# A change to a kernel

A Trainium2 kernel in Tile for eight cores. Each change is traced through the code before it is run; then its result is given, and at the end why.

## The inputs

From the reference program:

~~~python
D_MODEL = 1024
BATCH = 1
SEQ = 512
DEPTH = 2
HEAD_DIM = 64
BLOCK = 128
A_HEADS = 8
A_KV_HEADS = 2
WINDOW = 128
B_HEADS = 8
FOX_BIAS_INIT = 3.0
C_HEADS = 8
IDX_HEADS = 4
IDX_DIM = 64
DSA_TOPK_MAX = 256
D_HEADS = 8
MLA_Q_RANK = 256
MLA_KV_RANK = 128
MLA_NOPE = 64
MLA_ROPE = 32
MLA_V = 64
ROPE_THETA = 10000.0
N_EXPERTS = 16
N_GROUPS = 4
EXPERTS_PER_GROUP = N_EXPERTS // N_GROUPS
TOPK_GROUPS = 1
TOPK_EXPERTS = 2
D_FF_EXPERT = 512
LN_EPS = 1e-5
RMS_EPS = 1e-6
ALPHA = (2 * DEPTH) ** 0.25
BETA = (8 * DEPTH) ** -0.25
N_EVEN = (DEPTH + 1) // 2
N_ODD = DEPTH // 2
MIX_WIDTH = A_HEADS * HEAD_DIM + B_HEADS * HEAD_DIM
EVEN_SIZES = (A_HEADS * HEAD_DIM, A_KV_HEADS * HEAD_DIM, A_KV_HEADS * HEAD_DIM,
              B_HEADS * HEAD_DIM, B_HEADS * HEAD_DIM, B_HEADS * HEAD_DIM, B_HEADS)
EVEN_VALUE_SLOTS = (2, 5)
ODD_VALUE_SLOTS = (2,)
kernel_name = 'hybrid_swa_fox_dsa_mla_grouped_moe_deepnorm'
_drawn_inputs = setup_float32
def setup_float32(seed: int = 0) -> dict:
    key = jax.random.key(0)
    ks = jax.random.split(key, 20)
    nrm = lambda k, shape, scale: jax.random.normal(k, shape, jnp.float32) * scale
    even_in, odd_in = sum(EVEN_SIZES), sum(ODD_SIZES)
    ukv_scale = jnp.tile(jnp.concatenate([jnp.ones((MLA_NOPE,), jnp.float32),
                                          jnp.full((MLA_V,), BETA, jnp.float32)]), D_HEADS)
    return {
        'x': nrm(ks[0], (BATCH, SEQ, D_MODEL), 1.0),
        'even_w_in': nrm(ks[1], (N_EVEN, D_MODEL, even_in), D_MODEL ** -0.5) * _col_scale(EVEN_SIZES, EVEN_VALUE_SLOTS),
        'even_b_f': FOX_BIAS_INIT + nrm(ks[2], (N_EVEN, B_HEADS), 0.1),
        'even_sinks': nrm(ks[3], (N_EVEN, A_HEADS), 1.0),
        'odd_w_in': nrm(ks[4], (N_ODD, D_MODEL, odd_in), D_MODEL ** -0.5) * _col_scale(ODD_SIZES, ODD_VALUE_SLOTS),
        'odd_q_norm': 1.0 + nrm(ks[5], (N_ODD, MLA_Q_RANK), 0.02),
        'odd_kv_norm': 1.0 + nrm(ks[6], (N_ODD, MLA_KV_RANK), 0.02),
        'odd_w_uq': nrm(ks[7], (N_ODD, MLA_Q_RANK, D_HEADS * (MLA_NOPE + MLA_ROPE)), MLA_Q_RANK ** -0.5),
        'odd_w_ukv': nrm(ks[8], (N_ODD, MLA_KV_RANK, D_HEADS * (MLA_NOPE + MLA_V)), MLA_KV_RANK ** -0.5) * ukv_scale,
        'w_o': nrm(ks[9], (DEPTH, MIX_WIDTH, D_MODEL), MIX_WIDTH ** -0.5 * BETA),
        'ln_g': 1.0 + nrm(ks[10], (DEPTH, 2, D_MODEL), 0.02),
        'ln_b': nrm(ks[11], (DEPTH, 2, D_MODEL), 0.02),
        'router_w': nrm(ks[12], (D_MODEL, N_EXPERTS), D_MODEL ** -0.5),
        'router_b': nrm(ks[13], (N_EXPERTS,), 0.01),
        'moe_w_gate': nrm(ks[14], (DEPTH, N_EXPERTS, D_MODEL, D_FF_EXPERT), D_MODEL ** -0.5),
        'moe_w_up': nrm(ks[15], (DEPTH, N_EXPERTS, D_MODEL, D_FF_EXPERT), D_MODEL ** -0.5 * BETA),
        'moe_w_down': nrm(ks[16], (DEPTH, N_EXPERTS, D_FF_EXPERT, D_MODEL), D_FF_EXPERT ** -0.5 * BETA),
    }
def setup_float32(seed=0):
    import zlib
    import numpy as np
    out = dict(_drawn_inputs(seed))
    spreads = {}
    factors = {'even_b_f': 56.952,
     'even_sinks': 5.367,
     'odd_q_norm': 8.0,
     'odd_kv_norm': 8.0,
     'odd_w_uq': 2.9}
    for name, (base, spread) in spreads.items():
        noise = np.random.default_rng([zlib.crc32(name.encode()), seed]).standard_normal(out[name].shape)
        drawn = base * np.exp(spread * noise) if base else spread * noise
        out[name] = jnp.asarray(drawn.astype(out[name].dtype))
    for name, factor in factors.items():
        out[name] = (out[name] * factor).astype(out[name].dtype)
    return out
def setup_inputs():
    return {k: jnp.asarray(v).astype(jnp.bfloat16) for k, v in setup_float32(0).items()}
~~~

## The kernel

This version passes the check below. Parts that the changes do not touch are left out, as marked.

~~~python
import contextlib
import numpy as np
import ml_dtypes
from concourse import mybir
import concourse.bass as bass
A = mybir.ActivationFunctionType
O = mybir.AluOpType
X = mybir.AxisListType.X
bf = mybir.dt.bfloat16
f32 = mybir.dt.float32
i32 = mybir.dt.int32
# ... lines 12 to 17 stand in the diff
RG = [list(range(8))]
DBG = {}
def input_shard_spec():
    ax = ("core_a", "core_b", "hbm")
    return {
        "even_b_f": (None, ax),
# ... lines 24 to 28 left out
def _consts():
# ... lines 30 to 77 left out
    S = np.arange(512)
# ... lines 79 to 101 left out
def kernel(tc, ins, outs):
    nc = tc.nc
    V, S, G, PE, SP = nc.vector, nc.scalar, nc.gpsimd, nc.tensor, nc.sync
# ... lines 105 to 107 left out
    gpid = V.partition_id()
    with tc.sbuf_pool(name="sb", bufs=1) as sb:
        cur = [sb]
        cp = tc.psum_pool(name="ps", bufs=8)
        pp = [cp.__enter__()]
        def T(shape, dt, name, tag=None):
            return cur[0].tile(shape, dt, name=name, tag=tag or name)
        def G0(shape, dt, name, tag=None):
            return sb.tile(shape, dt, name=name, tag=tag or name)
        cnt = [0]
        def P(shape=(128, 512), dt=f32):
            cnt[0] += 1
            return pp[0].tile(list(shape), dt, name=f"ps{cnt[0]}", tag="bank")
# ... lines 121 to 123 left out
        def mm(o, l, r, s, e, **k):
            PE.matmul(o, l, r, start=s, stop=e, **k)
        evn = [0]
        def evac(o, i):
            evn[0] += 1
            if evn[0] % 2:
                V.tensor_copy(o, i)
            else:
                S.activation(o, i, A.Copy)
        def exch(dst, src, **kw):
            with tc.collective(replica_groups=RG, shared_outs=[dst], sems=1) as cc:
                (recv,) = cc.sems
                inc = cc.remote_dma_broadcast_einops(dst, src, remote_sem=recv, **kw)
                cc.wait_inc(recv, 16, acquire=[dst])
        chain = []
        def dep(inst, on, sync=True):
            tc.add_manual_dep(inst.ins, on.ins.name, mybir.DependencyInfo(
                mybir.DependencyClass.Sync if sync else mybir.DependencyClass.NoSync, mybir.DependencyReason.DATA), reason="pace")
        def bulk(o, i, after=None):
            ins_ = SP.dma_start(out=o, in_=i)
            if len(chain) >= 3:
                dep(ins_, chain[-3])
            if after is not None:
                dep(ins_, after)
            chain.append(ins_)
            return ins_
        def exch2(pairs, **kw):
            with tc.collective(replica_groups=RG, shared_outs=[d for d, _ in pairs], sems=len(pairs)) as cc:
                for (d, s_), sem in zip(pairs, cc.sems):
                    cc.remote_dma_broadcast_einops(d, s_, remote_sem=sem, **kw)
                for (d, s_), sem in zip(pairs, cc.sems):
                    cc.wait_inc(sem, 16, acquire=[d])
# ... lines 156 to 161 stand in the diff
            for i in range(n):
                ins_ = PE.matmul(p[:], wz[:, 0:128], wz[:], start=i == 0, stop=i == n - 1)
                first = first or ins_
                if i == 0 and after is not None:
                    dep(ins_, after)
            return first
# ... lines 168 to 173 left out
        for j in range(4):
            SP.dma_start(out=xs[:, j, :], in_=ins["x"][0, 128 * j:128 * j + 128, :])
        wl0 = p0.tile([128, 8, 385], bf, name="wl0")
        def wsl(lo, off, n):
            SP.dma_start(out=wl0[:, :, lo:lo + n],
                         in_=ins["even_w_in"][0, :, bass.ds(off, n)].rearrange("(a p) f -> p a f", p=128))
# ... lines 180 to 186 left out
        SP.dma_start(out=bfc[:, 0:1], in_=ins["even_b_f"][0:1, 0:1].broadcast_to([128, 1]))
        SP.dma_start(out=bfc[:, 1:2], in_=ins["even_sinks"][0:1, 0:1].broadcast_to([128, 1]))
# ... lines 189 to 191 left out
        SP.dma_start(out=am[:], in_=C["am"][bass.ds(pid, 1), :, :].rearrange("a p f -> (a p) f"))
# ... lines 193 to 197 left out
        for h in range(2):
            SP.dma_start(out=xo[64 * h:64 * h + 64, :], in_=ins["x"][0, bass.ds(pid * 64, 64), 512 * h:512 * h + 512])
        lng = T([128, 4, 512], bf, "lng")
        lnb = T([128, 4, 512], bf, "lnb")
        for h in range(2):
            sv = lambda a: a[:, :, 512 * h:512 * h + 512].rearrange("l i f -> (l i) f").unsqueeze(0).broadcast_to([64, 4, 512])
# ... lines 204 to 213 left out
        WG, WU, WD = [], [], []
# ... lines 215 to 218 left out
        def moe_pieces(l):
            wg, wu, wd = WG[l], WU[l], WD[l]
# ... lines 221 to 230 left out
        mp0 = moe_pieces(0)
        for o_, i_ in mp0[:2]:
            bulk(o_, i_)
        ident = cb[:, 0:128]
# ... lines 235 to 237 left out
        trid = cb[0:64, 1024:1152]
        onesd = cb[0:64, 1152:1280]
        iot = cb[:, 1280:1408]
# ... lines 241 to 256 left out
        for j in range(4):
            for q in range(2):
                pt = P((128, 512), bf)
# ... lines 260 to 398 left out
        def oproj(chunks, wo):
# ... lines 400 to 402 left out
            for i, (lh, wc) in enumerate(chunks):
                for h in range(2):
                    ins_ = PE.matmul(p[64 * h:64 * h + 64, :], lh, wo[:, wc, 512 * h:512 * h + 512], start=i == 0, stop=i == n - 1)
# ... lines 406 to 432 left out
        def lnout(v, rstd, gi, dst):
            return V.scalar_tensor_tensor(dst, v, rstd, lnb[:, gi, :], O.mult, O.add)
        def tr32(src, name):
            pt = P()
# ... lines 437 to 446 left out
        def gain(l, on):
            gsum = G0([128, 32], f32, f"gsum{l}")
            cg_ = G0([128, 8, 2], f32, f"cgb{l}")
            gb_ = G0([128, 8, 2, 16], f32, f"gw{l}")
            for i_, src in enumerate((lng, lnb)):
                pt = P((128, 512), bf)
                for c in range(4):
                    ti = PE.transpose(pt[:, 128 * c:128 * c + 128], src[:, 2 * l, 128 * c:128 * c + 128], ident)
                    dep(ti, on[0], False)
                dep(V.tensor_copy(cg_[:, :, i_].rearrange("p (h c) -> p h c", h=2), pt[:].rearrange("p (c h t) -> p h c t", c=4, h=2)[:, :, :, 0]), on[1], False)
            V.tensor_tensor(gb_[:], rwf[:].unsqueeze(2).broadcast_to([128, 8, 2, 16]), cg_[:].unsqueeze(3).broadcast_to([128, 8, 2, 16]), O.mult)
            V.reduce_sum(gsum[:], gb_[:].rearrange("p k a b -> p (a b) k"), axis=X)
            gw.append(gb_)
            return gsum
        def gain_sums(l, gsum, on):
            ps_ = P()
            dep(PE.matmul(ps_[:, 0:32], onesf, gsum[:], start=True, stop=True), on, False)
            sg_ = G0([128, 2, 16], f32, f"sgw{l}")
            V.tensor_copy(sg_[:].rearrange("p a b -> p (a b)"), ps_[:, 0:32])
            sgw.append(sg_)
        wmi = warm(3, mxi)
        gsum0 = gain(0, (wmi, mx0))
        class Router:
            def __init__(self, l):
                self.l = l
            def transposes(self, u, vi):
                pt = tr32(u, "r")
                self.xt = T([128, 4, 2, 64], f32, f"xrt{self.l}", tag="xrt")
                xfl = self.xt[:].rearrange("p c h t -> p (c h t)")
                for q in range(2):
                    V.tensor_copy(xfl[:, 256 * q:256 * q + 256], pt[:, 256 * q:256 * q + 256])
# ... lines 478 to 480 left out
                    for h in range(2):
                        mm(self.lg[64 * h:64 * h + 64, 0:16], self.xt[:, k % 4, k // 4, :], gw[self.l][:, k, 0, :], i == 0, i == 7)
            def finish(self, mean, rstd):
                l = self.l
                nz = T([128, 16], f32, f"nz{l}", tag="nz")
# ... lines 486 to 492 stand in the diff
            n = f"_{l}"
            def t16(nm, w=16, dt=f32):
                return T([128, w], dt, nm + n, tag=nm)
            aff = t16("aff")
            ai = V.tensor_scalar(aff[:], nz[:], 80.0, None, O.min)
            wmi = warm(10 if l else 7, ai)
            S.activation(aff[:], aff[:], A.Exp)
            V.tensor_scalar(aff[:], aff[:], 1.0, None, O.add)
            V.reciprocal(aff[:], aff[:])
            sel = t16("sel")
            V.tensor_tensor(sel[:], aff[:], rb[:], O.add)
            s2 = sel[:].rearrange("p (a b) -> p a b", b=2)
            hi = t16("hi", 8)
            ps2 = t16("ps2", 8)
            V.tensor_tensor(hi[:], s2[:, :, 0], s2[:, :, 1], O.max)
            V.tensor_tensor(ps2[:], s2[:, :, 0], s2[:, :, 1], O.add)
            h2 = hi[:].rearrange("p (a b) -> p a b", b=2)
            l2 = ps2[:].rearrange("p (a b) -> p a b", b=2)
            ta = t16("ta", 4)
            tb = t16("tb", 4)
            V.tensor_tensor(ta[:], h2[:, :, 0], h2[:, :, 1], O.add)
            V.tensor_tensor(tb[:], l2[:, :, 0], l2[:, :, 1], O.max)
            V.tensor_tensor(gsp[:, 0:4], ta[:], tb[:], O.max)
            V.reduce_max(mg[:, 0:1], gsp[:, 0:4], axis=X)
            gr = t16("gr", 8)
            V.match_replace(gr[:], mg[:], gsp[:], 1e30)
            V.scalar_tensor_tensor(sel[:].rearrange("p (a b) -> p a b", b=4), gr[:, 0:4].unsqueeze(2).broadcast_to([128, 4, 4]),
                                   -1e30, sel[:].rearrange("p (a b) -> p a b", b=4), O.add, O.add)
            mx = t16("mx", 8)
            V.max(mx[:], sel[:])
            V.memset(mx[:, 2:8], 3e38)
            em = t16("em")
            V.match_replace(em[:], mx[:], sel[:], 1e30)
            sm = t16("sm", 1)
            V.scalar_tensor_tensor(em[:], em[:], 1e29, aff[:], O.is_ge, O.mult, accum_out=sm[:])
            V.reciprocal(sm[:], sm[:])
            gt = t16("gt", 16, bf)
# ... lines 530 to 537 stand in the diff
                hook(gins)
            m = T([128, 16], bf, f"m{l}", tag="m")
            V.tensor_scalar(m[:], g2[:].rearrange("p e r -> p (e r)"), 0.0, None, O.is_gt)
            sc = t16("sc")
# ... lines 542 to 547 stand in the diff
            mm(pp[:, 0:16], onesd, mxx[0:64, :], False, True)
# ... lines 549 to 640 stand in the diff
                        V.tensor_scalar(Sb[:, 0, r, 64 * e:64 * e + 64], iot[:, 0:64], pos[:, k:k + 1], None, O.is_equal)
                        V.tensor_scalar(Sb[:, 1, r, 64 * e:64 * e + 64], iot[:, 0:64], pos[:, k:k + 1], g2h[:, k:k + 1], O.is_equal, O.mult)
                px = [P(), P()]
                for r in range(8):
                    for h in range(2):
                        mm(px[h][:], Sb[64 * h:64 * h + 64, 0, r, :], xe[64 * h:64 * h + 64, r, :], r == 0, r == 7)
                for h in range(2):
                    evac(xb2[:, 0, 4 * h:4 * h + 4, :].rearrange("p a b -> p (a b)"), px[h][:])
                for h in range(2):
                    pt_ = P((128, 512), bf)
                    for c in range(4):
                        PE.transpose(pt_[:, 128 * c:128 * c + 128], xb2[:, 0, 4 * h + c, :], ident)
                    evac(xb2[:, 1, 4 * h:4 * h + 4, :].rearrange("p a b -> p (a b)"), pt_[:])
                pgt, pup = P(), P()
                for dst, w in ((pgt, wg), (pup, wu)):
                    for k in range(8):
                        for e in range(2):
                            mm(dst[64 * e:64 * e + 64, :], xb2[:, 1, k, 64 * e:64 * e + 64], w[:, e, k, :], k == 0, k == 7)
                th = T([128, 512], f32, f"tho{l}", tag="th")
                S.activation(th[:], pgt[:], A.Tanh, scale=0.5)
                V.scalar_tensor_tensor(th[:], th[:], 1.0, pgt[:], O.add, O.mult)
                hb = T([128, 512], bf, f"hbo{l}", tag="hT0")
                V.tensor_tensor(hb[:], th[:], pup[:], O.mult)
                hT = T([128, 4, 128], bf, f"hTo{l}", tag="hT1")
                pt_ = P((128, 512), bf)
                for f in range(4):
                    PE.transpose(pt_[:, 128 * f:128 * f + 128], hb[:, 128 * f:128 * f + 128], ident)
                evac(hT[:].rearrange("p a b -> p (a b)"), pt_[:])
                y = T([128, 1024], bf, f"yo{l}", tag="y0")
                for h in range(2):
                    py = P()
                    for f in range(4):
                        for e in range(2):
                            mm(py[64 * e:64 * e + 64, :], hT[:, f, 64 * e:64 * e + 64], wd[:, e, f, 512 * h:512 * h + 512], f == 0, f == 3)
                    evac(y[:, 512 * h:512 * h + 512], py[:])
                ST = T([128, 8, 64], bf, f"STo{l}", tag="ST")
                pt_ = P((128, 512), bf)
                for r in range(8):
                    PE.transpose(pt_[:, 64 * r:64 * r + 64], Sb[0:64, 1, r, :], ident[0:64, 0:64])
                evac(ST[:].rearrange("p r t -> p (r t)"), pt_[:])
                for r in range(8):
# ... lines 682 to 709 stand in the diff
        pool1 = tc.sbuf_pool(name="sb1", bufs=1, reuse_waits="tile")
        pool1_t = cur[0] = pool1.__enter__()
        w1 = T([128, 8, 1380], bf, "w1")
        wuq = T([128, 2, 768], bf, "wuq")
# ... lines 714 to 730 stand in the diff
            small.append(SP.dma_start(out=gcb[:, 0:1], in_=ins["odd_kv_norm"][0:1, :].rearrange("o p -> p o")))
            for a in range(2):
                small.append(SP.dma_start(out=gcb[:, 1 + a:2 + a], in_=ins["odd_q_norm"][0:1, 128 * a:128 * a + 128].rearrange("o p -> p o")))
            small.append(SP.dma_start(out=rtk[:], in_=C["rt"][bass.ds(pid, 1), :, :].rearrange("a p f -> (a p) f")))
            small.append(SP.dma_start(out=mk[:], in_=C["mk"][bass.ds(pid, 1), :, :].rearrange("a p f -> (a p) f")))
# ... lines 736 to 749 stand in the diff
                S.activation(wrr[:, a, 1, :, 0:16], uqv[:, a, :, 80:96], A.Copy)
                S.activation(wrr[:, a, 1, :, 16:32], uqv[:, a, :, 64:80], A.Copy)
        cur[0] = sb
        p, fi = oproj([(mixR[:, r, :], r) for r in range(8)], wo0)
        for o_, i_ in mp0[2:5]:
            bulk(o_, i_, fi)
        gain_sums(0, gsum0, fi)
        x1 = T([128, 512], bf, "x1")
        x1f = T([128, 512], f32, "x1f")
        rt = Router(0)
        v0, mean0, rstd0 = lnorm(xo[:], p[:], 0, rt)
# ... lines 761 to 767 stand in the diff
        x2f = T([128, 512], f32, "x2f")
        v, _, rstd = lnorm(x1f[:], p[:], 1)
        lnout(v[:], rstd, 1, x2f[:])
        if DBG:
            V.tensor_copy(x2[:], x2f[:])
# ... lines 773 to 775 left out
        cp.__exit__(None, None, None)
# ... lines 777 to 784 left out
        wt[0] = psX.tile([128, 512], f32, name="wd", tag="wd")
        def L(nm):
            return psL.tile([128, 512], f32, name=nm, tag="lg")
        pt = L("ptm")
        for c in range(4):
            PE.transpose(pt[:, 128 * c:128 * c + 128], x2f[:, 128 * c:128 * c + 128], idf)
        xt = T([128, 4, 2, 64], bf, "x2t")
        xtl = T([128, 4, 2, 64], bf, "x2tl")
        a_, b_ = xt[:].rearrange("p c h t -> p (c h t)"), xtl[:].rearrange("p c h t -> p (c h t)")
        S.activation(a_[:, 0:256], pt[:, 0:256], A.Copy)
        V.tensor_copy(a_[:, 256:512], pt[:, 256:512])
        def xk(k):
            return xt[:, k % 4, k // 4, :]
        def xkk(k):
            return (xt if k < 8 else xtl)[:, k % 4, (k % 8) // 4, :]
        pk = P()
        for k in range(8):
            mm(pk[0:64, 0:64], w1[:, k, 512:576], xk(k), k == 0, k == 7)
            mm(pk[64:128, 0:64], w1[:, k, 896:960], xk(k), k == 0, k == 7)
        for k in range(8):
            mm(pk[0:64, 64:128], w1[:, k, 576:640], xk(k), k == 0, k == 7)
        kv1 = T([128, 2, 64], bf, "kv1")
        warm(1)
        G.memset(kv1[64:128, 1, :], 0.0)
        V.tensor_copy(kv1[:, 0, :], pk[:, 0:64])
# ... lines 810 to 816 stand in the diff
                mm(pqi[64:128, 64 * h:64 * h + 64], w1[:, k, 640 + 64 * h:704 + 64 * h], xk(k), k == 0, k == 7, skip_group_check=True)
        for k in range(8):
            for h in range(2):
                mm(pqi[64 * h:64 * h + 64, 256:258], xk(k), w1[:, k, 960 + h:964:2], k == 0, k == 7, skip_group_check=True)
        qiT = T([128, 256], bf, "qiT")
# ... lines 822 to 833 stand in the diff
            mm(psc[q][:], qiT[:, 128 * q:128 * q + 128], kAv[:, 0, :, :], True, True)
        for k in range(8, 16):
            lat_mm(k)
        sct0 = G0([128, 512], f32, "sct0", tag="y0")
        sct1 = G0([128, 512], f32, "sct1", tag="y1")
        rl = S.activation(sct1[:], psc[1][:], A.Relu)
        s0i = V.tensor_scalar(sct0[:], psc[0][:], 0.0, wi[:, 0:1], O.max, O.mult)
        V.scalar_tensor_tensor(sct0[:], sct1[:], wi[:, 1:2], sct0[:], O.mult, O.add)
        scs = G0([64, 512], f32, "scs", tag="th")
        V.tensor_tensor(scs[:], sct0[0:64, :], mk[0:64, :], O.add)
        sco = T([64, 512], bf, "sco")
        V.tensor_tensor(sco[:], scs[:], sct0[64:128, :], O.add)
        pq1 = L("pq1")
        for h in range(8):
            for k in range(8):
                mm(pq1[0:64, 64 * h:64 * h + 64], w1[:, k, 64 * h:64 * h + 64], xk(k), k == 0, k == 7, skip_group_check=True)
        sqj = T([128, 256], bf, "sqj")
        ss = T([128, 2], f32, "ss")
        dep(S.activation(sqj[0:64, 0:128], pkq[0:64, 0:128], A.Square, accum_out=ss[0:64, 0:1]), rl, False)
        S.activation(sqj[64:128, :], pkq[64:128, 0:256], A.Square, accum_out=ss[64:128, 0:1])
        ssi = V.tensor_scalar(ss[:, 1:2], ss[:, 0:1], cf[:, 490:491], cf[:, 491:492], O.mult, O.add)
        G.tensor_tensor(ss[:, 1:2], ss[:, 1:2], mhalf, O.pow)
        krf = T([64, 3, 32], f32, "krf")
        dep(ssi, s0i, False)
        krf_i = V.tensor_tensor(krf[:, 0, :], pkq[0:64, 128:160], rtk[:, 0:32], O.mult)
        dep(krf_i, s0i, False)
        krf_i = V.tensor_tensor(krf[:, 1, 0:16], pkq[0:64, 144:160], rtk[:, 32:48], O.mult)
        dep(krf_i, s0i, False)
        krf_i = V.tensor_tensor(krf[:, 1, 16:32], pkq[0:64, 128:144], rtk[:, 48:64], O.mult)
        dep(krf_i, s0i, False)
        kn = T([64, 256], f32, "kn")
        V.tensor_tensor(kn[:, 128:256].rearrange("p (a b) -> p a b", a=4), krf[:, 0, :].unsqueeze(1).broadcast_to([64, 4, 32]),
                        krf[:, 1, :].unsqueeze(1).broadcast_to([64, 4, 32]), O.add)
        S.activation(kn[:, 0:128], pkq[0:64, 0:128], A.Copy, scale=ss[0:64, 1:2])
        ptk = P()
        warm(3, rl)
        for i in range(2):
            PE.transpose(ptk[:, 64 * i:64 * i + 64], kn[:, 128 * i:128 * i + 128], idf[0:64, 0:64])
        kv2 = T([128, 4, 64], bf, "kv2")
        kvi = S.activation(kv2[:, 0, :], ptk[:, 0:64], A.Copy, scale=gcol[:, 0:1])
        S.activation(kv2[:, 1, :], ptk[:, 64:128], A.Copy)
# ... lines 875 to 945 left out
        for o_, i_ in moe_pieces(1):
# ... lines 947 to 950 left out
        def search():
# ... lines 952 to 963 left out
            ge = T([64, 1], f32, "gebit")
# ... lines 965 to 973 left out
            th = T([64, 1], f32, "thr")
# ... lines 975 to 985 left out
        PT = {"D": G0([128, 4, 4, 128], bf, "PTD", tag="Sl"), "C": G0([128, 4, 4, 128], bf, "PTC", tag="xg")}
# ... lines 987 to 996 left out
        def tr_(nm, e, m, pr):
# ... lines 998 to 1007 left out
            dst, src = PT[nm][:, :, pr, :], p2[:].rearrange("p (b c) -> p b c", b=4)
# ... lines 1009 to 1031 left out
        ukv = wukv[:].rearrange("p (h x) -> p h x", h=8)
        LD = [L(f"LD{i}") for i in range(4)]
        for pr in range(4):
# ... lines 1035 to 1038 left out
        for _ in range(10):
            next(sg)
        for pr in range(4):
            mkD(LD[pr], pr)
        for pr in range(4):
            d2i = mkD2(LD[pr], pr)
        for src, dst, f_, w_ in ((vct, vcs, 64, 64), (ckt, cks, 128, 128)):
            pt = P((128, 512), bf)
# ... lines 1047 to 1050 left out
        for pr in range(4):
# ... lines 1052 to 1066 left out
        for pr in range(4):
# ... lines 1068 to 1079 left out
        for pr in range(4):
# ... lines 1081 to 1084 left out
        for i in range(4):
            for h in range(2):
                pwi = PE.matmul(pw[64 * h:64 * h + 64, :], oD[:, i, :], wo1[:, 4 + i, 512 * h:512 * h + 512], start=i == 0, stop=False, skip_group_check=True)
                dep(pwi, c3i, False)
        dep(warm(2), pwi, False)
        em_ = []
        for pr in range(4):
            m = sm_max("C", LC[pr], pr)
            em_.append((sm_exp("C", LC[pr], m, pr), m))
        po = L("poC")
        def avC(pr):
            for b in range(4):
                for e in range(2):
                    mm(po[64 * e:64 * e + 64, 64 * pr:64 * pr + 64], vcs[:, b, :], PT["C"][:, b, pr, 64 * e:64 * e + 64], b == 0, b == 3, skip_group_check=True)
            V.tensor_copy(oC[:, pr, :], po[:, 64 * pr:64 * pr + 64])
        def opC(pr):
            for h in range(2):
                dep(PE.matmul(pw[64 * h:64 * h + 64, :], oC[:, pr, :], wo1[:, pr, 512 * h:512 * h + 512], start=False, stop=pr == 3, skip_group_check=True), pwi, False)
        for pr in range(4):
            ti = tr_("C", em_[pr][0], em_[pr][1], pr)
            if pr == 0:
                dep(warm(2), ti, False)
# ... lines 1107 to 1115 left out
        x3 = T([128, 512], bf, "x3")
        x3f = T([128, 512], f32, "x3f", tag="x1f")
        rt = Router(1)
        v2, mean2, rstd2 = lnorm(x2f[:], p[:], 2, rt)
        lnout(v2[:], rstd2, 2, x3[:])
        nz = rt.finish(mean2, rstd2)
        cg.__exit__(None, None, None)
        cl.__exit__(None, None, None)
        cx.__exit__(None, None, None)
        cw.__exit__(None, None, None)
        wt[0] = None
# ... lines 1127 to 1133 stand in the diff
        for q in range(2):
            V.scalar_tensor_tensor(x4[:, q, :], v[:, 256 * q:256 * q + 256], rstd, lnb[:, 3, 256 * q:256 * q + 256], O.mult, O.add)
        exch2([(fin[:, q, :, :], x4[:, q, :]) for q in range(2)], repeat="R p f -> S p R f")
        for q in range(2):
            for h in range(2):
                SP.dma_start(out=out[0, :, 512 * h + 256 * q:512 * h + 256 * q + 256].rearrange("(r t) f -> t r f", t=64), in_=fin[64 * h:64 * h + 64, q, :, :])
        pool1.__exit__(None, None, None)
        cp.__exit__(None, None, None)
~~~

## The check

Each version is built for the chip and then run in the instruction-level simulator with its race detector on. The run must end, and the outputs must be finite and agree with the reference within bounds. A version can fail by a data race, a semaphore race, a deadlock, NaN or inf, wrong values, a read of memory that it has not written, or a refusal by the build. The simulator fills memory that was never written with NaN and refuses most reads of bytes that still belong to an earlier tile. Tile gives a tile its slot at its first write; tiles of one tag take their slots in the order in which the code first writes them, while other ready work may be reordered; a deadlock over slots is found when the kernel is built. The race detector takes semaphore waits and drains, with what follows from them, as order. Queue order serves between TensorE's matmuls and transposes, except in the row-tile case below; on another engine it does not order a compute instruction's write after an earlier compute instruction's read, whatever the distance. It also counts as data races, when nothing orders them, two engines on one PSUM bank and 32-partition quadrant, reads included; two matmuls from different row tiles of one tiling mode into one bank and quadrant; and two Pool instructions in which different Q7 cores both read or both write the same 16 partitions, the cores being counted from each operand's start partition. A wait on an engine's compute instruction covers its earlier compute instructions. Most reads of SBUF or PSUM bytes last written under another tensor's name are refused, padding included.

## Change 1, to the kernel above

~~~diff
--- before.py
+++ after.py
@@ -12,6 +12,7 @@
 u32 = mybir.dt.uint32
 BF = ml_dtypes.bfloat16
 CAP = 104
+ROWS = 32
 NEG = -1e30
 BIG = 2.0 ** 100
 ALPHA = 4.0 ** 0.25
@@ -156,6 +157,8 @@
         wz = T([128, 512], bf, "wz")
         V.memset(wz[:], 0.0)
         wt = [None]
+        pre = T([128, 2], bf, "pre")
+        V.tensor_copy(pre[:], wz[:, bass.ds(gpid * 2, 2)])
         def warm(n, after=None):
             p = wt[0] or P()
             first = None
@@ -486,7 +489,7 @@
                 V.scalar_tensor_tensor(nz[:], sgw[l][:, 0, :], mean, self.lg[:, 0:16], O.mult, O.subtract)
                 V.scalar_tensor_tensor(nz[:], nz[:], rstd, sgw[l][:, 1, :], O.mult, O.subtract)
                 return nz
-        def moe(l, xb, nz, later, hook=None, prep=None):
+        def moe(l, xb, nz, later, xres, hook=None, hook2=None):
             wg, wu, wd = WG[l], WU[l], WD[l]
             xe = T([128, 8, 512], bf, f"xe{l}", tag="xe")
             exch(xe[:], xb[:], repeat="R p f -> S p R f")
@@ -530,8 +533,7 @@
             gti = V.tensor_scalar(gt[:], em[:], sm[:], None, O.mult)
             ge = T([128, 8, 16], bf, f"ge{l}", tag="ge")
             exch(ge[:], gt[:], repeat="R p f -> S p R f")
-            if l == 0:
-                gain_sums(1, gain(1, (wmi, gti)), wmi)
+            later()
             g2 = T([128, 2, 8], bf, f"g2{l}", tag="g2")
             gins = V.tensor_copy(g2[:].rearrange("p e r -> p r e"), ge[:, :, bass.ds(gpid * 2, 2)])
             if hook:
@@ -542,6 +544,15 @@
             V.tensor_tensor_scan(sc[:], rsm, m[:], 0.0, O.mult, O.add)
             mxx = T([128, 16], bf, f"mxx{l}", tag="mxx")
             V.tensor_tensor(mxx[:], sc[:], m[:], O.subtract)
+            uu = T([128, 16], bf, f"uu{l}", tag="uu")
+            gm = T([128, 8, 2], bf, f"gm{l}", tag="gm")
+            G.tensor_scalar(gm[:].rearrange("p s e -> p (s e)"), gt[:], 0.0, None, O.is_gt)
+            G.tensor_tensor(uu[:, 8:16], gm[:, :, 0], gm[:, :, 1], O.max)
+            MU = T([64, 192], bf, f"MU{l}", tag="MU")
+            G.tensor_scalar(MU[:, 0:128], ge[0:64, :, :].rearrange("p r e -> p (r e)"), 0.0, None, O.is_gt)
+            G.tensor_tensor(uu[:, 0:8], m[:, 0:8], m[:, 8:16], O.max)
+            mv = MU[:, 0:128].rearrange("p (x e) -> p x e", e=2)
+            G.tensor_tensor(MU[:, 128:192], mv[:, :, 0], mv[:, :, 1], O.max)
             warm(1, gins)
             pp = P()
             mm(pp[:, 0:16], trid, m[0:64, :], True, False)
@@ -549,92 +560,10 @@
             pos = t16("pos")
             V.tensor_scalar(pos[:], m[:], -4096.0, 4096.0, O.mult, O.add)
             V.tensor_tensor(pos[:], pos[:], pp[:, 0:16], O.add)
-            scb = T([128, 2], bf, f"scb{l}", tag="scb")
-            V.tensor_copy(scb[:], sc[:, 7:16:8])
-            pn = P()
-            mm(pn[0:1, 0:2], onesd[:, 0:1], scb[0:64, :], True, True)
             warm(2)
-            ci = T([1, 4], i32, f"ci{l}", tag="ci")
-            V.tensor_copy(ci[:, 0:2], pn[0:1, 0:2])
-            V.tensor_tensor(ci[:, 2:3], ci[:, 0:1], ci[:, 1:2], O.max)
-            part = T([128, 2, 8, 256], bf, f"part{l}", tag="part")
-            lastp = [None]
-            def chunk(j):
-                nn = f"{l}_{j}"
-                Sl = T([128, 8, 2 * CAP], bf, "Sl" + nn, tag="Sl")
-                xg = T([128, 8, 2 * CAP], bf, "xg" + nn, tag="xg")
-                pb = [[P(), P()], [P(), P()]]
-                for r in range(8):
-                    for e in range(2):
-                        k = 8 * e + r
-                        V.tensor_scalar(Sl[:, r, CAP * e:CAP * e + CAP], iot[:, 0:CAP], pos[:, k:k + 1], None, O.is_equal)
-                    for c in range(4):
-                        for h in range(2):
-                            mm(pb[c // 2][h][:, 2 * CAP * (c % 2):2 * CAP * (c % 2) + 2 * CAP], xe[64 * h:64 * h + 64, r, 128 * c:128 * c + 128],
-                               Sl[64 * h:64 * h + 64, r, :], r == 0 and c % 2 == 0, r == 7, skip_group_check=True)
-                for cp in range(2):
-                    for h in range(2):
-                        evac(xg[:, 4 * h + 2 * cp:4 * h + 2 * cp + 2, :].rearrange("p a b -> p (a b)"), pb[cp][h][:, 0:4 * CAP])
-                HT = []
-                for e in range(2):
-                    pgt, pup = P(), P()
-                    for f in range(4):
-                        for dst, w in ((pgt, wg), (pup, wu)):
-                            for k in range(8):
-                                mm(dst[:, CAP * f:CAP * f + CAP], w[:, e, k, 128 * f:128 * f + 128], xg[:, k, CAP * e:CAP * e + CAP], k == 0, k == 7)
-                    th = T([128, 512], f32, f"th{nn}{e}", tag="th")
-                    hT = T([128, 4, CAP], bf, f"hT{nn}{e}", tag=f"hT{e}")
-                    for q in range(2):
-                        sl_ = slice(2 * CAP * q, 2 * CAP * q + 2 * CAP)
-                        S.activation(th[:, sl_], pgt[:, sl_], A.Tanh, scale=0.5)
-                        V.scalar_tensor_tensor(th[:, sl_], th[:, sl_], 1.0, pgt[:, sl_], O.add, O.mult)
-                        hi_ = V.tensor_tensor(hT[:, 2 * q:2 * q + 2, :].rearrange("p a b -> p (a b)"), th[:, sl_], pup[:, sl_], O.mult)
-                    HT.append(hT)
-                    if e == 0:
-                        dep(later(), hi_, False)
-                        ST = T([128, 2, 8, 64], bf, "ST" + nn, tag="ST")
-                        for e2 in range(2):
-                            pt_ = P((128, 512), bf)
-                            for r in range(8):
-                                PE.transpose(pt_[0:CAP, 64 * r:64 * r + 64], Sl[0:64, r, CAP * e2:CAP * e2 + CAP], ident[0:64, 0:64])
-                            evac(ST[0:CAP, e2, :, :].rearrange("p r t -> p (r t)"), pt_[0:CAP, :])
-                        gsl = T([128, 2], f32, "gsl" + nn, tag="gsl")
-                        pg = P()
-                        for e2 in range(2):
-                            for r in range(8):
-                                mm(pg[0:CAP, e2:e2 + 1], Sl[0:64, r, CAP * e2:CAP * e2 + CAP], g2[0:64, e2, r:r + 1], r == 0, r == 7, skip_group_check=True)
-                        V.tensor_scalar(gsl[0:CAP, :], pg[0:CAP, 0:2], 0.5, None, O.mult)
-                Y = []
-                for e in range(2):
-                    y = T([128, 1024], bf, f"y{nn}{e}", tag=f"y{e}")
-                    for h in range(2):
-                        py = P()
-                        for f in range(4):
-                            mm(py[0:CAP, :], HT[e][:, f, :], wd[:, e, f, 512 * h:512 * h + 512], f == 0, f == 3)
-                        if h == 0:
-                            V.tensor_scalar(y[0:CAP, 0:512], py[0:CAP, :], gsl[0:CAP, e:e + 1], None, O.mult)
-                        else:
-                            S.activation(y[0:CAP, 512:1024], py[0:CAP, :], A.Copy, scale=gsl[0:CAP, e:e + 1])
-                    Y.append(y)
-                for q in range(2):
-                    for r2 in range(4):
-                        pr = P()
-                        for ri in range(2):
-                            for e in range(2):
-                                for h in range(2):
-                                    mm(pr[64 * h:64 * h + 64, 256 * ri:256 * ri + 256], ST[0:CAP, e, 2 * r2 + ri, :],
-                                       Y[e][0:CAP, 512 * h + 256 * q:512 * h + 256 * q + 256], e == 0, e == 1, skip_group_check=True)
-                        dst = part[:, q, 2 * r2:2 * r2 + 2, :].rearrange("p a b -> p (a b)")
-                        if j == 0:
-                            if r2 % 2 == 0:
-                                V.tensor_copy(dst, pr[:])
-                            else:
-                                lastp[0] = S.activation(dst, pr[:], A.Copy)
-                        else:
-                            V.tensor_tensor(dst, dst, pr[:], O.add)
-            def over(g2h):
-                Sb = T([128, 2, 8, 128], bf, f"Sb{l}", tag="Sl")
-                xb2 = T([128, 2, 8, 128], bf, f"xb2{l}", tag="xg")
+            def over(dense, sa, sx, g2h):
+                Sb = sa.rearrange("p (a r s) -> p a r s", a=2, r=8)
+                xb2 = sx.rearrange("p (a k s) -> p a k s", a=2, k=8)
                 for r in range(8):
                     for e in range(2):
                         k = 8 * e + r
@@ -682,28 +611,127 @@
                     pr = P()
                     for h in range(2):
                         mm(pr[64 * h:64 * h + 64, :], ST[:, r, :], y[:, 512 * h:512 * h + 512], True, True)
-                    V.tensor_tensor(part[:, :, r, :], part[:, :, r, :], pr[:].rearrange("p (q f) -> p q f", q=2), O.add)
-            chunk(0)
-            rcv = T([128, 2, 8, 256], bf, f"rcv{l}", tag="xe2")
+                    V.tensor_tensor(dense[:, r, :], dense[:, r, :], pr[:], O.add)
+            Sl = T([128, 8, 2 * CAP], bf, f"Sl{l}", tag="Sl")
+            xg = T([128, 8, 2 * CAP], bf, f"xg{l}", tag="xg")
+            pb = [[P(), P()], [P(), P()]]
+            pu = P()
+            for r in range(8):
+                for e in range(2):
+                    k = 8 * e + r
+                    sli = V.tensor_scalar(Sl[:, r, CAP * e:CAP * e + CAP], iot[:, 0:CAP], pos[:, k:k + 1], None, O.is_equal)
+                for c in range(4):
+                    for h in range(2):
+                        gai = PE.matmul(pb[c // 2][h][:, 2 * CAP * (c % 2):2 * CAP * (c % 2) + 2 * CAP], xe[64 * h:64 * h + 64, r, 128 * c:128 * c + 128],
+                                        Sl[64 * h:64 * h + 64, r, :], start=r == 0 and c % 2 == 0, stop=r == 7, skip_group_check=True)
+                if r == 2:
+                    dep(PE.matmul(pu[:, 0:192], onesd, MU[:], start=True, stop=True, skip_group_check=True), gai, False)
+                    dep(PE.matmul(pu[:, 192:208], trid, uu[0:64, :], start=True, stop=True, skip_group_check=True), gai, False)
+            ld = t16("ld", 20)
+            dep(V.reduce_sum(ld[:, 0:16], pu[:, 0:128].rearrange("p (r e) -> p e r", e=16), axis=X), sli, False)
+            V.reduce_max(ld[:, 16:17], ld[:, 0:16], axis=X)
+            V.reduce_max(ld[:, 17:18], pu[:, 128:192], axis=X)
+            V.scalar_tensor_tensor(ld[:, 18:19], ld[:, 16:17], float(ROWS - CAP), ld[:, 17:18], O.add, O.max)
+            ci = T([1, 4], i32, f"ci{l}", tag="ci")
+            V.tensor_copy(ci[:, 2:3], ld[0:1, 18:19])
+            V.tensor_scalar(ld[:, 19:20], ld[:, 18:19], float(ROWS), None, O.is_le)
+            qp = t16("qp")
+            V.tensor_scalar(qp[:], uu[:], -4096.0, 4096.0, O.mult, O.add)
+            qpi = V.tensor_tensor(qp[:], qp[:], pu[:, 192:208], O.add)
+            for cp in range(2):
+                for h in range(2):
+                    o_, i_ = xg[:, 4 * h + 2 * cp:4 * h + 2 * cp + 2, :].rearrange("p a b -> p (a b)"), pb[cp][h][:, 0:4 * CAP]
+                    if h == 0:
+                        dep(V.tensor_copy(o_, i_), qpi, False)
+                    else:
+                        S.activation(o_, i_, A.Copy)
             rv = nc.values_load(ci[0:1, 2:3], min_val=0, max_val=512)
-            with tc.If(rv > CAP):
+            with tc.If(rv > ROWS):
+                slow = T([128, 8192], bf, f"slow{l}", tag="wo")
+                dense = slow[:, 4096:8192].rearrange("p (r f) -> p r f", r=8)
+                V.memset(slow[:, 4096:8192], 0.0)
                 g2h = T([128, 16], f32, f"g2h{l}", tag="g2h")
                 V.tensor_scalar(g2h[:], g2[:].rearrange("p e r -> p (e r)"), 0.5, None, O.mult)
-                V.tensor_scalar(pos[:], pos[:], 64.0 - CAP, None, O.add)
-                with tc.For_i(0, -(-(512 - CAP) // 64), 1):
+                V.tensor_scalar(pos[:], pos[:], 64.0, None, O.add)
+                with tc.For_i(0, 8, 1):
                     V.tensor_scalar(pos[:], pos[:], -64.0, None, O.add)
-                    over(g2h)
-            exch2([(rcv[:, q, :, :], part[:, q, :, :]) for q in range(2)], rearrange="R p S f -> S p R f")
-            warm(5)
+                    over(dense, slow[:, 0:2048], slow[:, 2048:4096], g2h)
+                rcd = T([128, 8, 512], bf, f"rcd{l}", tag="xe2")
+                exch(rcd[:], dense, rearrange="R p S f -> S p R f")
+                pr = P()
+                for r in range(8):
+                    mm(pr[:], ident, rcd[:, r, :], r == 0, r == 7)
+                V.scalar_tensor_tensor(xres, pr[:], 1.0 / ALPHA, xres, O.mult, O.add)
+            if hook2:
+                hook2()
+            EQ = T([64, 2, 16, 16], bf, f"EQ{l}", tag="EQ")
+            V.tensor_tensor(EQ[:], iot[0:64, 0:32].rearrange("p (b q) -> p b q", b=2).unsqueeze(2).broadcast_to([64, 2, 16, 16]),
+                            qp[0:64, :].unsqueeze(1).unsqueeze(3).broadcast_to([64, 2, 16, 16]), O.is_equal)
+            Qe = T([64, 2, 2, 8, 16], bf, f"Qe{l}", tag="Qe")
+            for e in range(2):
+                V.tensor_tensor(Qe[:, e], EQ[:, :, 0:8, :], g2[0:64, e, :].unsqueeze(1).unsqueeze(3).broadcast_to([64, 2, 8, 16]), O.mult)
+            HT = []
+            for e in range(2):
+                pgt, pup = P(), P()
+                for f in range(4):
+                    for dst, w in ((pgt, wg), (pup, wu)):
+                        for k in range(8):
+                            ui_ = PE.matmul(dst[:, CAP * f:CAP * f + CAP], w[:, e, k, 128 * f:128 * f + 128], xg[:, k, CAP * e:CAP * e + CAP], start=k == 0, stop=k == 7)
+                th = T([128, 512], f32, f"th{l}{e}", tag="th")
+                hT = T([128, 4, CAP], bf, f"hT{l}{e}", tag=f"hT{e}")
+                for q in range(2):
+                    sl_ = slice(2 * CAP * q, 2 * CAP * q + 2 * CAP)
+                    S.activation(th[:, sl_], pgt[:, sl_], A.Tanh, scale=0.5)
+                    V.scalar_tensor_tensor(th[:, sl_], th[:, sl_], 1.0, pgt[:, sl_], O.add, O.mult)
+                    V.tensor_tensor(hT[:, 2 * q:2 * q + 2, :].rearrange("p a b -> p (a b)"), th[:, sl_], pup[:, sl_], O.mult)
+                HT.append(hT)
+                if e == 0:
+                    ST = T([128, 2, 2, 128], bf, f"ST{l}", tag="ST")
+                    pt_ = P()
+                    for e2 in range(2):
+                        ov_ = pt_[0:CAP, 256 * e2:256 * e2 + 256].rearrange("p (b r q) -> p b r q", b=2, r=8)
+                        for r in range(8):
+                            dep(PE.matmul(ov_[:, :, r, :], Sl[0:64, r, CAP * e2:CAP * e2 + CAP], Qe[:, e2, :, r, :], start=True, stop=True, skip_group_check=True), ui_, False)
+                    S.activation(ST[0:CAP].rearrange("p e b x -> p (e b x)"), pt_[0:CAP, :], A.Copy)
+                    Bm = T([128, 2, 64], bf, f"Bm{l}", tag="Bm")
+                    pt_ = P((128, 512), bf)
+                    for b in range(2):
+                        dep(PE.transpose(pt_[:, 64 * b:64 * b + 64], EQ[:, b, 8:16, :].rearrange("p s q -> p (s q)"), ident[0:64, 0:64]), ui_, False)
+                    S.activation(Bm[:].rearrange("p b t -> p (b t)"), pt_[:, 0:128], A.Copy, scale=ld[:, 19:20])
+            Y = [T([128, 1024], bf, f"y{l}{e}", tag=f"y{e}") for e in range(2)]
+            part = T([128, 2, 1024], bf, f"part{l}", tag="part")
+            rcv = T([128, 2, 2, 512], bf, f"rcv{l}", tag="rcvc")
+            def down(e, h):
+                py = P()
+                for f in range(4):
+                    mm(py[0:CAP, :], HT[e][:, f, :], wd[:, e, f, 512 * h:512 * h + 512], f == 0, f == 3)
+                if e == 0:
+                    V.tensor_scalar(Y[e][0:CAP, 512 * h:512 * h + 512], py[0:CAP, :], 0.5, None, O.mult)
+                else:
+                    S.activation(Y[e][0:CAP, 512 * h:512 * h + 512], py[0:CAP, :], A.Copy, scale=0.5)
+            def comb(h):
+                for b in range(2):
+                    pr = P()
+                    for e in range(2):
+                        mm(pr[:], ST[0:CAP, e, b, :], Y[e][0:CAP, 512 * h:512 * h + 512], e == 0, e == 1)
+                    if b == 0:
+                        V.tensor_copy(part[:, b, 512 * h:512 * h + 512], pr[:])
+                    else:
+                        S.activation(part[:, b, 512 * h:512 * h + 512], pr[:], A.Copy)
+            down(0, 0)
+            down(1, 0)
+            down(0, 1)
+            comb(0)
+            down(1, 1)
+            comb(1)
+            exch2([(rcv[:, h], part[:, :, 512 * h:512 * h + 512]) for h in range(2)], rearrange="R (S q) b f -> S (R q) b f")
+            warm(4)
             p = P()
             fi = None
-            for q in range(2):
-                for r in range(8):
-                    ins_ = PE.matmul(p[:, 256 * q:256 * q + 256], ident, rcv[:, q, r, :], start=r == 0, stop=r == 7)
+            for h in range(2):
+                for b in range(2):
+                    ins_ = PE.matmul(p[64 * h:64 * h + 64, :], Bm[:, b, :], rcv[:, h, b, :], start=b == 0, stop=b == 1)
                     fi = fi or ins_
-            if prep:
-                with tc.issue_after(ins_.ins):
-                    prep()
             return p, fi
         cur[0] = sb
         pool0.__exit__(None, None, None)
@@ -714,17 +742,23 @@
         wukv = T([128, 1024], bf, "wukv")
         mk = T([128, 512], bf, "mk")
         rp = T([128, 128], f32, "rp")
-        wo1 = G0([128, 8, 1024], bf, "wo1", tag="wo")
         gcb = T([128, 3], bf, "gcb")
         gcol = T([128, 3], f32, "gcol")
         rtk = T([64, 64], f32, "rtk")
         wrr = T([128, 2, 2, 8, 32], bf, "wrr")
         wukT = T([128, 4, 128], bf, "wukT")
+        def load_e1(after):
+            for o_, i_ in mp0[5:8]:
+                bulk(o_, i_, after)
+        def load_w1(k, after=None):
+            bulk(w1[:, 2 * k:2 * k + 2, :], ins["odd_w_in"][0, 256 * k:256 * k + 256, :].rearrange("(a p) f -> p a f", p=128), after)
+        def load_wd():
+            for o_, i_ in mp0[8:]:
+                bulk(o_, i_)
+            for k in range(3):
+                load_w1(k)
         def load_l1(after):
-            for o_, i_ in mp0[5:]:
-                bulk(o_, i_, after)
-            for k in range(4):
-                bulk(w1[:, 2 * k:2 * k + 2, :], ins["odd_w_in"][0, 256 * k:256 * k + 256, :].rearrange("(a p) f -> p a f", p=128), after)
+            load_w1(3, after)
             bulk(wuq[:], ins["odd_w_uq"][0, :, :].rearrange("(a p) f -> p a f", p=128), after)
             bulk(wukv[:], ins["odd_w_ukv"][0, :, :], after)
             small = []
@@ -736,14 +770,14 @@
             small.append(SP.dma_start(out=rp[:], in_=C["rp"][bass.ds(pid, 1), :, :].rearrange("a p f -> (a p) f")))
             for s_ in small:
                 dep(s_, after)
-        def prep_l1():
-            S.activation(gcol[:], gcb[:], A.Copy)
+        def prep_l1(on):
+            dep(S.activation(gcol[:], gcb[:], A.Copy), on[0], False)
             uqv = wuq[:].rearrange("p a (h x) -> p a h x", h=8)
             ukv = wukv[:].rearrange("p (h x) -> p h x", h=8)
             pt = P()
             for j in range(4):
                 for e in range(2):
-                    mm(pt[64 * e:64 * e + 64, 128 * j:128 * j + 128], ukv[:, 2 * j + e, 0:64], ident, True, True, skip_group_check=True)
+                    dep(PE.matmul(pt[64 * e:64 * e + 64, 128 * j:128 * j + 128], ukv[:, 2 * j + e, 0:64], ident, start=True, stop=True, skip_group_check=True), on[1], False)
             S.activation(wukT[:].rearrange("p a b -> p (a b)"), pt[:], A.Copy)
             for a in range(2):
                 S.activation(wrr[:, a, 0, :, :], uqv[:, a, :, 64:96], A.Copy)
@@ -761,7 +795,9 @@
         lnout(v0[:], rstd0, 0, x1[:])
         nz = rt.finish(mean0, rstd0)
         dbg("x0a", x1[:])
-        p, fi = moe(0, x1, nz, lambda: lnout(v0[:], rstd0, 0, x1f[:]), load_l1, prep_l1)
+        p, fi = moe(0, x1, nz, lambda: lnout(v0[:], rstd0, 0, x1f[:]), x1f[:], load_e1, load_wd)
+        load_l1(fi)
+        wo1 = G0([128, 8, 1024], bf, "wo1", tag="wo")
         for k in range(4):
             bulk(wo1[:, 2 * k:2 * k + 2, :], ins["w_o"][1, 256 * k:256 * k + 256, :].rearrange("(r p) n -> p r n", p=128), fi)
         x2 = T([128, 512], bf, "x2")
@@ -810,7 +846,7 @@
         S.activation(kv1[0:64, 1, :], pk[0:64, 64:128], A.Copy)
         kvA = T([128, 8, 2, 64], bf, "kvA")
         exch(kvA[:], kv1[:], repeat="R p a f -> S p R a f")
-        V.tensor_tensor(b_, pt[:], a_, O.subtract)
+        xli = V.tensor_tensor(b_, pt[:], a_, O.subtract)
         pqi, pkq = P(), L("pkq")
         for h in range(4):
             for k in range(8):
@@ -822,12 +858,15 @@
         G.memset(qiT[0:64, :], 0.0)
         S.activation(qiT[64:128, :], pqi[64:128, 0:256], A.Copy)
         wi = T([128, 2], f32, "wi")
-        S.activation(wi[:], pqi[:, 256:258], A.Copy)
+        wii = S.activation(wi[:], pqi[:, 256:258], A.Copy)
+        lmi = [None]
         def lat_mm(k):
             mm(pkq[0:64, 0:160], xkk(k), w1[:, k % 8, 1220:1380], k == 0, k == 15)
-            mm(pkq[64:128, 0:256], xkk(k), w1[:, k % 8, 964:1220], k == 0, k == 15)
+            lmi[0] = PE.matmul(pkq[64:128, 0:256], xkk(k), w1[:, k % 8, 964:1220], start=k == 0, stop=k == 15)
         for k in range(8):
             lat_mm(k)
+        prep_l1((wii, lmi[0]))
+        gain_sums(1, gain(1, (lmi[0], xli)), lmi[0])
         kAv = kvA[:].rearrange("p r a t -> p a r t")
         psc = [L("psc0"), L("psc1")]
         for q in range(2):
@@ -1127,7 +1166,7 @@
         cp = tc.psum_pool(name="ps2", bufs=8, reuse_waits="tile")
         pp[0] = cp.__enter__()
         dbg("x1a", x3[:])
-        p, fi = moe(1, x3, nz, lambda: lnout(v2[:], rstd2, 2, x3f[:]))
+        p, fi = moe(1, x3, nz, lambda: lnout(v2[:], rstd2, 2, x3f[:]), x3f[:])
         x4 = T([128, 2, 256], bf, "x4")
         v, _, rstd = lnorm(x3f[:], p[:], 3)
         fin = T([128, 2, 8, 256], bf, "fin", tag="xe")
~~~

### Trace

1. The diff, in order.
 - `ROWS = 32`, and a two-column tile `pre` copied from `wz`.
 - `moe` takes `xres, hook, hook2`, and `later()` moves before `g2`.
 - New Pool ops write `uu`, `gm` and `MU` (new tags).
 - `chunk` is removed. `over` now works on slices of a tile `slow` (tag "wo") and adds into `dense`.
 - The gather is inlined with a bank `pu`, and `ld`, `ci`, `qp` are computed from it.
 - The `If` moves before the expert matmuls and gains a collective into `rcd` (tag "xe2").
 - `hook2()` follows the `If`. `EQ`, `Qe`, `ST`, `Bm`, a smaller `part` and `rcv` (tag "rcvc") replace the dense exchange.
 - Weight loads split into `load_e1`, `load_wd` and `load_l1`. `wo1` is created after `moe`.
 - `prep_l1` and the layer-1 gains move next to `lat_mm`.

2. Pool ops. `gm` covers 128 partitions, `MU` partitions 0 to 63, and all operands start at partition 0. Core k therefore serves the same 16 partitions in every one of them, and no operand lies in PSUM. `uu[:, 0:8]` ORs `m[:, 0:8]` with `m[:, 8:16]`, which is e=0 with e=1 for each r. `uu[:, 8:16]` is the same OR for own tokens per destination core. Both halves are written before `trid` reads `uu[0:64, :]`.

3. Is bank `pu` safe? Columns 0:192 come from one start/stop matmul and columns 192:208 from a second. The Trainium skill's PSUM page says a `first_mm` clears bits over the bank and not data, so the second leaves the first's sums in place. Both have K=64 at row 0, so they share a row tile. The h=1 gathers write `pb[..][1]`, another bank. Readers are on VectorE only.

4. The condition. `ld[:,18]` = max(max load + 32 − 104, max pair count). It exceeds 32 exactly when an expert has over 104 tokens or a pair over 32. `MU` comes from the all-gathered `ge`, so every core takes the same branch and the collective in the `If` is uniform. `ci[:, 2:3]`, the only column read, is written.

5. Compact combine, by shapes. `EQ` is [64,2,16,16] = 512 elements. The `iot` view is [64,2,1,16] and the `qp` view [64,1,16,1], both broadcast, with three free dims as in `gb_`. For e2=1, r=7, `ov_[:, :, 7, :]` is [104,2,16], as is the product with `Qe[:, 1, :, 7, :]`. Its columns are 256 + 128b + 112 to 127, inside the 512-column bank. The evacuation fills `ST[0:CAP]`, and `comb` reads only `ST[0:CAP]` and `Y[e][0:CAP]`, both written.

6. Exchange. `part` is [128,2,1024], and all four (b,h) blocks are written. Partition 16S+q goes to 16R+q at core S. `Bm` has rows (s q), because `EQ[:, b, 8:16, :]` is [64,128] transposed to [128,64]. The output `p[64h:64h+64]` with K=128 covers the whole [128,512], with start at b=0. Positions agree on both sides because both use the same bf16 gates and the same `trid` prefix.

7. Banks. Before the experts: `pp`, the warm banks, four `pb` and `pu`. `pp`, the four `pb` and `pu` have their readers before the `If`; `qpi` precedes the VectorE `xg` copies, as its NoSync edge asks. No new tile needs a bank whose release depends on itself.

8. Tag "wo". `slow` is 16 KiB per partition, equal to `wo1`. `wo0` is read in `oproj` before `slow`'s memset, and `wo1` is created after `moe(0)`, so the slot order matches code order. `Sb` takes `slow[:, 0:2048]`, `xb2` 2048:4096 and `dense` 4096:8192, all disjoint.

9. Moved layer-1 preparation. `wuq` and `wukv` are loaded by `load_l1(fi)`, ahead of `prep_l1`. `gain(1, ...)` appends `gw[1]` and `sgw[1]` before `Router(1)` is built. Its NoSync edges go to `lmi` on PE and `xli` on VectorE, both issued earlier.

10. Who writes the weights before the `If` reads them? `over` reads `wg`, `wu` and `wd`: `mm(py[64 * e:64 * e + 64, :], hT[:, f, ...], wd[:, e, f, ...], ...)`. The previous hook issued `mp0[5:]`, everything remaining, right after `gins`, so all three tiles were written in code before `over`. Now the order is: `mp0[:2]` at the start, `mp0[2:5]` at `oproj`, `load_e1` with `mp0[5:8]` in the hook, then the `If`, and only then `hook2()`, where `load_wd` issues `mp0[8:]`.

11. Which bytes are `mp0[8:]`? The body of `moe_pieces` is left out. The printed names say it: `load_e1` finishes expert 1's gate and up pieces, and `load_wd` loads the down projection. Eight pieces for gate and up of two experts fit the cuts. On that reading `wd` of layer 0 has no write before the `If`.

12. What follows? The slow branch's read of `wd` comes in program order before any write of that tile. Tile gives a slot at the first write, and here the first accessor is a read inside the conditional block, with the DMA behind it. A dependency tracker orders the DMA after that read, so no edge can make the read wait for the data. This holds in the emitted program even if the branch is not taken. If it is taken in layer 0, `py` reads memory that has not been filled.

13. Does the branch run? A pair averages about 13 of 64 tokens and an expert 64 against 104, so it probably does not. The failure then rests on the read-before-write being found when tiles are placed. Layer 1 loads its pieces through `moe_pieces(1)` well before `moe(1)`, so that layer is clean.

14. Weighing. The fast path's arithmetic, banks and tags hold in the printed lines. The one order that no line closes is `wd` read in `over` ahead of `hook2()`. It is met first, in layer 0. The forecast is a read of memory that was never written. The left-out pieces list and the probably untaken branch leave real room for a pass.

Verdict before the run: it reads memory that it has not written, or goes out of bounds (chance of passing: 42 in 100).

### Result

The version was refused by the build.

~~~text
AssertionError: tensor_tensor on nc.gpsimd: max with in0 dt.bfloat16, in1 dt.bfloat16 and out dt.bfloat16 has no Pool-engine datapath: with a floating-point out the Pool engine runs only pow, or add, subtract and mult on floating-point inputs (neuron-cc: NCC_IBIR766 "the Pool engine only supports pow/add/subtract/mult for float TensorTensor", or NCC_IXCG966 / NCC_IXCG083 when in0 is a 32- or 64-bit integer); use nc.vector.tensor_tensor
~~~

## Trying a fix

The message names a Pool tensor_tensor with max on bfloat16 inputs and output; it prints no line number. Change 1 adds three such calls: into `uu[:, 8:16]`, `uu[:, 0:8]` and `MU[:, 128:192]`. The first is reached in code first, after a Pool `is_gt` into `gm` that was accepted. Pool's `tensor_tensor` has no floating-point max, so none of the three can stay as written; the message itself names VectorE, where the router already runs `O.max`. The operands and 0/1 results stay as they are. A second order is mended too: `over` reads `wd` inside the `If`, while `load_wd` issues `mp0[8:]` only afterwards. Those pieces likely hold the down projection, since `moe_pieces` is left out. Issuing `mp0[5:]` in the first hook, as before, places them ahead of the branch.

~~~diff
--- before.py
+++ after.py
@@ -548,10 +548,10 @@
             gm = T([128, 8, 2], bf, f"gm{l}", tag="gm")
             G.tensor_scalar(gm[:].rearrange("p s e -> p (s e)"), gt[:], 0.0, None, O.is_gt)
-            G.tensor_tensor(uu[:, 8:16], gm[:, :, 0], gm[:, :, 1], O.max)
+            V.tensor_tensor(uu[:, 8:16], gm[:, :, 0], gm[:, :, 1], O.max)
             MU = T([64, 192], bf, f"MU{l}", tag="MU")
             G.tensor_scalar(MU[:, 0:128], ge[0:64, :, :].rearrange("p r e -> p (r e)"), 0.0, None, O.is_gt)
-            G.tensor_tensor(uu[:, 0:8], m[:, 0:8], m[:, 8:16], O.max)
+            V.tensor_tensor(uu[:, 0:8], m[:, 0:8], m[:, 8:16], O.max)
             mv = MU[:, 0:128].rearrange("p (x e) -> p x e", e=2)
-            G.tensor_tensor(MU[:, 128:192], mv[:, :, 0], mv[:, :, 1], O.max)
+            V.tensor_tensor(MU[:, 128:192], mv[:, :, 0], mv[:, :, 1], O.max)
             warm(1, gins)
             pp = P()
@@ -749,11 +749,9 @@
         wukT = T([128, 4, 128], bf, "wukT")
         def load_e1(after):
-            for o_, i_ in mp0[5:8]:
+            for o_, i_ in mp0[5:]:
                 bulk(o_, i_, after)
         def load_w1(k, after=None):
             bulk(w1[:, 2 * k:2 * k + 2, :], ins["odd_w_in"][0, 256 * k:256 * k + 256, :].rearrange("(a p) f -> p a f", p=128), after)
         def load_wd():
-            for o_, i_ in mp0[8:]:
-                bulk(o_, i_)
             for k in range(3):
                 load_w1(k)
~~~

No Pool max remains, and the two Pool comparisons feed VectorE through tiles whose dependencies Tile tracks. The patch adds no tile and no bank, and every remaining layer-0 weight piece is issued before the branch. The risk lies in what the refusal hid: the collective inside the `If`, bank pressure where `prep_l1` and the layer-1 gains now run, and the compact combine. The printed lines favour a pass, but left-out pools leave doubt. Chance of passing: 70 in 100.

The patched version was refused by the build.

~~~text
ValueError: Not enough space for pool "sb1" with 65.46875 kb per partition, max_allocated=0 in MemoryType.SB. There was 64.125 kb per partition left
Pool allocated at kernel.py:739
~~~

### A second try, on top of the first

The first fault is gone: no Pool refusal returns, and the space fault it hid now shows. Pool "sb1" needs 65.46875 kb per partition, but 64.125 kb is left, a shortage of 1.34375 kb or 1376 bytes. "sb1" gained no tile, since `wo1` is a `G0` tile; the growth is in `sb`. The change adds `EQ` and `Qe` at 1024 bytes each, `rcvc` 4096, `MU` 384, `Bm` 256 and small tiles, against 4096 saved in `part` and 1024 in `ST`: likely about 1.8 kb more, as left-out tiles could share old tags. A repair must return 1376 bytes. One tile holding `EQ` and `Qe` under "wo" returns 2048, whatever else shares old tags. It follows `slow`, which ends in the `If`, and precedes the next `wo1` load, so no live tile is displaced.

~~~diff
--- before.py
+++ after.py
@@ -665,10 +665,11 @@
             if hook2:
                 hook2()
-            EQ = T([64, 2, 16, 16], bf, f"EQ{l}", tag="EQ")
-            V.tensor_tensor(EQ[:], iot[0:64, 0:32].rearrange("p (b q) -> p b q", b=2).unsqueeze(2).broadcast_to([64, 2, 16, 16]),
+            cq = T([64, 1024], bf, f"cq{l}", tag="wo")
+            EQ = cq[:, 0:512].rearrange("p (b s q) -> p b s q", b=2, s=16)
+            V.tensor_tensor(EQ, iot[0:64, 0:32].rearrange("p (b q) -> p b q", b=2).unsqueeze(2).broadcast_to([64, 2, 16, 16]),
                             qp[0:64, :].unsqueeze(1).unsqueeze(3).broadcast_to([64, 2, 16, 16]), O.is_equal)
-            Qe = T([64, 2, 2, 8, 16], bf, f"Qe{l}", tag="Qe")
+            Qe = cq[:, 512:1024].rearrange("p (e b r q) -> p e b r q", e=2, b=2, r=8)
             for e in range(2):
-                V.tensor_tensor(Qe[:, e], EQ[:, :, 0:8, :], g2[0:64, e, :].unsqueeze(1).unsqueeze(3).broadcast_to([64, 2, 8, 16]), O.mult)
+                V.tensor_tensor(Qe[:, e, :, :, :], EQ[:, :, 0:8, :], g2[0:64, e, :].unsqueeze(1).unsqueeze(3).broadcast_to([64, 2, 8, 16]), O.mult)
             HT = []
             for e in range(2):
~~~

The 2048 bytes returned exceed the 1376 missing, leaving 672 spare, and the "wo" slot already holds 16 KiB. The order `wo0`, `slow`, `cq`, `wo1` matches the first writes in code, and readers of `cq` finish without needing `wo1`, so no cycle arises. Doubt remains over another pool placed later, the banks taken by `prep_l1` and the gains, and the collective inside the `If`, none of which has run yet. Chance of passing: 60 in 100.

The patched version passed the check.

The run confirms that both refusals are gone: the patch cures them and keeps the change's design, though it was not run on a chip. It gives up the late issue of `mp0[8:]`. That hunk rests on a guess at the left-out `moe_pieces`, and no run tested it alone. "`sb1` gained no tile" holds for the printed lines; the code that selects the pool for layer 1 is left out. `cq` also waits for its predecessors in "wo".

## Why change 1 failed

The first refusal rests on the rule in the message: with a floating-point output, Pool's `tensor_tensor` runs only pow, or add, subtract and mult on floating-point inputs. The three OR operations came with the change, and the printed baseline's one `G.tensor_tensor` uses `O.pow`, which the rule allows.

The second refusal rests on a space rule: all pools open together must fit in a partition, and every tag of a pool keeps a slot as large as its largest tile. "wo" was already sized by the 16 KiB weight tile, so a further tile under it costs nothing. Before the change `part` was 4096 bytes larger and `ST` 1024 bytes larger, but `rcvc`, `EQ` and `Qe` (6144 bytes together), `MU` and `Bm` did not exist, and the pools fitted.

On a chip. The build refuses this version, so no program exists and nothing reaches a chip.

The trace in hindsight. Step 2 checked start partitions, cores and PSUM for the new Pool ops, then accepted "`uu[:, 0:8]` ORs `m[:, 0:8]` with `m[:, 8:16]`" without asking whether Pool can run `O.max` on bf16. The baseline's printed Pool `tensor_tensor` gave no precedent for max.

Step 8 sized `slow` against `wo1`, but no step added up the bytes of the new tags, so the space fault was not foreseen.

Steps 10 to 12 built the forecast on `hook2()` standing after the `If`. Neither refusal concerns that order, and the patched version no longer has it, so its pass neither bears the forecast out nor refutes it. Step 11 took the contents of `mp0[8:]` from the name `load_wd`, and step 12 rests on that guess; its order would stand in the emitted program, but an untaken branch would execute no read. Step 14 did not weigh a build refusal, and its statement that the tags hold left out their bytes. Step 9 credits `gain` with appending `sgw[1]`; `gain_sums` appends it, in the same added line, so nothing turns on this.

To carry over. When a change adds elementwise work on the Pool engine, check each call's ALU operation together with its input and output dtypes, as well as its memory and partitions: with a floating-point output, a `tensor_tensor` there may be only pow, or add, subtract or mult on floating-point inputs, so max is refused. When it adds or resizes tags, compare the bytes per partition before and after with the space that is left, since every tag keeps its slots.
